# A change to a kernel

A Trainium2 kernel in Tile. Each change is traced through the code before it is run; then its result is given, and at the end why.

## The inputs

From the reference program:

~~~python
D_MODEL = 1024
BATCH = 1
SEQ = 1024
DEPTH = 1
N_META = 16
EPS = 1e-6
SSM_D_INNER = 2 * D_MODEL
SSM_HEAD_DIM = 64
SSM_HEADS = SSM_D_INNER // SSM_HEAD_DIM
SSM_GROUPS = 4
SSM_STATE = 128
SSM_CONV = 4
SSM_CHUNK = 128
SSM_CONV_DIM = SSM_D_INNER + 2 * SSM_GROUPS * SSM_STATE
MLA_HEADS = 8
MLA_Q_LORA = D_MODEL // 2
MLA_KV_LORA = D_MODEL // 4
MLA_NOPE = 128
MLA_ROPE = 64
MLA_V = 128
ROPE_THETA = 10000.0
Q_BLOCK = 128
D_FF = 4 * D_MODEL
IN_SPLITS = [SSM_D_INNER, SSM_CONV_DIM, SSM_HEADS, MLA_Q_LORA, MLA_KV_LORA, MLA_ROPE, D_MODEL, D_MODEL]
IN_DIM = sum(IN_SPLITS)
kernel_name = "hybrid_ssd_mla_meta_block"
_first_inputs = setup_inputs
~~~

The reference program's inputs, by name, type and shape:

~~~text
x: float32 [1, 1024, 1024]
meta_tokens: float32 [16, 1024]
norm_mix_w: float32 [1, 1024]
w_in: float32 [1, 1024, 8032]
conv_w: float32 [1, 4, 3072]
conv_b: float32 [1, 3072]
dt_bias: float32 [1, 32]
a_log: float32 [1, 32]
d_skip: float32 [1, 32]
ssm_norm_w: float32 [1, 2048]
q_norm_w: float32 [1, 512]
kv_norm_w: float32 [1, 256]
w_uq: float32 [1, 512, 1536]
w_ukv: float32 [1, 256, 2048]
w_branch_ssm: float32 [1, 2048, 1024]
w_branch_mla: float32 [1, 1024, 1024]
w_out: float32 [1, 1024, 1024]
norm_mlp_w: float32 [1, 1024]
w_mlp_up: float32 [1, 1024, 4096]
w_mlp_down: float32 [1, 4096, 1024]
final_norm_w: float32 [1024]
~~~

## The kernel

This version passes the check below. Parts that the changes do not touch are left out, as marked.

~~~python
from contextlib import ExitStack
import numpy as np
import concourse.bass as bass
import concourse.tile as tile
from concourse import mybir
from concourse._compat import with_exitstack
from concourse.masks import make_identity
F32 = mybir.dt.float32
F32R = mybir.dt.float32r
AF = mybir.ActivationFunctionType
ALU = mybir.AluOpType
AX = mybir.AxisListType
PSUM = bass.MemoryType.PSUM
DRAM = bass.MemoryType.DRAM
P = 128
D = 1024
S = 1024
NM = 16
L = S + NM
NT = S // P
KD = D // P
EPS = 1e-6
XBC, DT0, CQ, CKV, KR, GATE = 2048, 5120, 5152, 5664, 5920, 5984
HEADS, NG, HPG = 32, 4, 8
QH, NOPE, ROPE, DV = 8, 128, 64, 128
SCALE = float((NOPE + ROPE) ** -0.5)
DFF = 4096
CH3 = [(0, 348), (348, 346), (694, 346)]
CH2 = [(0, 512), (512, 512)]
TILES = [(NM, 0)] + [(P, NM + P * i) for i in range(NT)]
@with_exitstack
def hybrid_block(ctx: ExitStack, tc: tile.TileContext, a: dict, stop: str = ""):
    nc = tc.nc
    pe, act, dve, pool, sp = nc.tensor, nc.scalar, nc.vector, nc.gpsimd, nc.sync
    def f(ap):
        return ap.bitcast(F32)
    const = ctx.enter_context(tc.tile_pool(name="const", bufs=1))
    dram = ctx.enter_context(tc.tile_pool(name="dram", bufs=1, space=DRAM))
    stage = ctx.enter_context(tc.tile_pool(name="stage", bufs=3))
    whl = ctx.enter_context(tc.tile_pool(name="whl", bufs=4))
    ident = const.tile([P, P], F32, name="ident")
    make_identity(nc, ident)
    nhalf = const.tile([P, 9], F32, name="nhalf")
    pool.memset(nhalf, -0.5)
    d_cq = dram.tile([P, 2, 4, S], F32R, name="d_cq")
    d_ckv = dram.tile([P, 2, 2, L], F32R, name="d_ckv")
    d_kr = dram.tile([P, 2, L], F32R, name="d_kr")
    d_qp = dram.tile([P, QH, S], F32R, name="d_qp")
    d_z = dram.tile([P, 16, S], F32, name="d_z")
    d_g = dram.tile([P, 16, S], F32, name="d_g")
    d_acs = dram.tile([NT * HEADS, P], F32, name="d_acs")
    d_y = dram.tile([P, 2, 16, S], F32R, name="d_y")
    d_o = dram.tile([P, 2, 8, S], F32R, name="d_o")
    d_m = dram.tile([P, 2, 8, S], F32R, name="d_m")
    def split_sbuf(hi, lo, src):
        act.copy(out=hi, in_=src)
        dve.tensor_tensor(out=lo, in0=src, in1=f(hi), op=ALU.subtract)
    def wunit(src, dims, hl_pool=None):
        st = stage.tile([P, 1024], F32, tag="st", name="st")
# ... lines 60 to 62 left out
        if len(src.shape) == 4:
            for k in range(dims[0]):
                sp.dma_start(out=sv[:, k], in_=src[:, k])
        else:
            sp.dma_start(out=sv if len(src.shape) == 3 else st, in_=src)
        w = (hl_pool or whl).tile([P, 2, 1024], F32R, tag="w", name="w")
        split_sbuf(w[:, 0, :], w[:, 1, :], st)
        return [w[:, j, :].rearrange(pat, **kw) for j in (0, 1)]
    def pair_units(w_dram, col, nk=8):
        us = [
            wunit(w_dram[4 * P * q : 4 * P * (q + 1), col : col + 256].rearrange("(k p) c -> p k c", p=P), (4, 256))
            for q in range(nk // 4)
        ]
        return lambda j, k: [u[:, k % 4, j * P : (j + 1) * P] for u in us[k // 4]]
    def single_unit(w_dram, col):
        u = wunit(w_dram[:, col : col + P].rearrange("(k p) c -> p k c", p=P), (8, P))
        return lambda j, k: [v[:, k, :] for v in u]
    def mm(out, l, r, start, stop):
        pe.matmul(out=out, lhsT=l, rhs=r, start=start, stop=stop)
    def mm3(outs, wk, xk, nk):
        for c, o in enumerate(outs):
            for k in range(nk):
                wh, wl = wk(k)
                mm(o, wh, xk(0, k, c), k == 0, False)
                mm(o, wh, xk(1, k, c), False, False)
                mm(o, wl, xk(0, k, c), False, k == nk - 1)
    def split_psum(hi, lo, ps):
        act.copy(out=hi, in_=ps)
        dve.tensor_tensor(out=lo, in0=ps, in1=f(hi), op=ALU.subtract)
    def rstd(pl, ss, n, eps, tag):
        T = ss.shape[0]
        r = pl.tile([P, 1], F32, tag=tag, name=tag)
        dve.tensor_scalar(out=r[:T], in0=ss, scalar1=1.0 / n, scalar2=eps, op0=ALU.mult, op1=ALU.add)
        pool.tensor_tensor(out=r[:T], in0=r[:T], in1=nhalf[:T, 0:1], op=ALU.pow)
        return r[:T]
    rside = tc.using_default_side("right")
    with rside:
        up = ctx.enter_context(ExitStack())
        upool = up.enter_context(tc.tile_pool(name="upool", bufs=1, reuse_waits="tile"))
        uT = upool.tile([P, 2, KD, L], F32R, name="uT")
    ssd = ExitStack()
    sk = ssd.enter_context(tc.tile_pool(name="sk", bufs=1))
    pmm = ssd.enter_context(tc.tile_pool(name="pmm", bufs=3, space=PSUM))
    pc = ssd.enter_context(tc.tile_pool(name="pc", bufs=5, space=PSUM))
    dtv = sk.tile([P, 9, HEADS], F32, name="dtv")
    wdec = sk.tile([P, 9, HEADS], F32, name="wdec")
    acs = sk.tile([P, 9, HEADS], F32, name="acs")
    eacs = sk.tile([P, 9, HEADS], F32, name="eacs")
    cdec = sk.tile([P, 9, HEADS], F32, name="cdec")
    tri = sk.tile([P, P], F32, name="tri")
    ones = sk.tile([P, P], F32, name="ones")
    dskip = sk.tile([P, HEADS], F32, name="dskip")
    cw = sk.tile([P, 24, 4], F32, name="cw")
    cb = sk.tile([P, 24], F32, name="cb")
    pool.memset(ones, 1.0)
    dtr = sk.tile([P, 9, HEADS], F32, name="dtr")
    krr = sk.tile([P, 9, ROPE], F32, name="krr")
    alog = sk.tile([P, HEADS], F32, name="alog")
    rope_c = sk.tile([P, 9, 32], F32, name="rope_c")
    rope_s = sk.tile([P, 9, 32], F32, name="rope_s")
    pool.memset(krr, 0.0)
    pool.memset(dtr, 0.0)
    xsp = ssd.enter_context(tc.tile_pool(name="xsp", bufs=4, reuse_waits="tile"))
    sd1 = ssd.enter_context(tc.tile_pool(name="sd1", bufs=1, reuse_waits="tile"))
    gtp = ssd.enter_context(tc.tile_pool(name="gtp", bufs=3, reuse_waits="tile"))
    raws = [sd1.tile([P, L + 3], F32, name=f"raw{j}") for j in range(2)]
    def normed(pl, dst, src, w, n, T, tag):
        ss = pl.tile([P, 1], F32, tag="ss" + tag, name="ss")
        act.activation(out=dst, in_=src, func=AF.Square, accum_out=ss[:T])
        r = rstd(pl, ss[:T], n, EPS, "r" + tag)
        dve.scalar_tensor_tensor(out=dst, in0=src, scalar=r, in1=w[:T], op0=ALU.mult, op1=ALU.mult)
    with ExitStack() as pa:
        ap1 = pa.enter_context(tc.tile_pool(name="ap1", bufs=1))
        ap2 = pa.enter_context(tc.tile_pool(name="ap2", bufs=2))
        mixw = ap1.tile([P, D], F32, name="mixw")
        kvw = ap1.tile([P, 256], F32, name="kvw")
        dtb = ap1.tile([P, HEADS], F32, name="dtb")
        t1w = ap1.tile([P, KD, 2, 352], F32R, name="t1w")
        def load_x(i):
            T, off = TILES[i]
            xt = ap2.tile([P, D], F32, tag="xt", name="xt", bufs=4)
            sp.dma_start(out=xt[:T], in_=a["meta"] if i == 0 else a["x"][off - NM : off - NM + T, :])
            return xt
        xts = {i: load_x(i) for i in range(2)}
        sp.dma_start(out=mixw, in_=a["mix_w"].partition_broadcast(P))
        for i in range(2, 4):
            xts[i] = load_x(i)
        for k0, n in ((0, 3), (3, 3), (6, 2)):
            st = stage.tile([P, 1024], F32, tag="st", name="st")
            v = st[:, : 320 * n].rearrange("p (k c) -> p k c", c=320)
            rows = a["w_in"][k0 * P : (k0 + n) * P, CKV : CKV + 320]
            sp.dma_start(out=v, in_=rows.rearrange("(k p) c -> p k c", p=P))
            split_sbuf(t1w[:, k0 : k0 + n, 0, :320], t1w[:, k0 : k0 + n, 1, :320], v)
        st = stage.tile([P, 1024], F32, tag="st", name="st")
        v = st[:, :256].rearrange("p (k c) -> p k c", k=KD)
        sp.dma_start(out=v, in_=a["w_in"][:, DT0 : DT0 + HEADS].rearrange("(k p) c -> p k c", p=P))
        split_sbuf(t1w[:, :, 0, 320:], t1w[:, :, 1, 320:], v)
        sp.dma_start(out=kvw, in_=a["kv_w"].partition_broadcast(P))
        sp.dma_start(out=dtb, in_=a["dt_bias"].partition_broadcast(P))
        sp.dma_start(out=alog, in_=a["a_log"].partition_broadcast(P))
        first_pair = pair_units(a["w_in"], XBC)
        sp.dma_start(out=tri, in_=a["tri"])
        sp.dma_start(out=dskip, in_=a["d_skip"].partition_broadcast(P))
        sp.dma_start(out=cw, in_=a["conv_w"])
        sp.dma_start(out=cb, in_=a["conv_b"])
        sp.dma_start(out=rope_c, in_=a["rope_c"])
        sp.dma_start(out=rope_s, in_=a["rope_s"])
        dve.tensor_scalar(out=cw, in0=cw, scalar1=0.5, scalar2=None, op0=ALU.mult)
        dve.tensor_scalar(out=cb, in0=cb, scalar1=0.5, scalar2=None, op0=ALU.mult)
        def transposed_u(i):
            T, off = TILES[i]
            xt = xts.pop(i)
            if i + 4 < 9:
                xts[i + 4] = load_x(i + 4)
            xn = ap2.tile([P, D], F32, tag="xn", name="xn")
            normed(ap2, xn[:T], xt[:T], mixw, D, T, "x")
            for h in range(2):
                tp = pc.tile([P, 4, P], F32, tag="c", name="tp")
                for j in range(4):
                    k = 4 * h + j
                    pe.transpose(out=tp[:, j, :T], in_=xn[:T, k * P : (k + 1) * P], identity=ident[:T, :T])
                ks = slice(4 * h, 4 * h + 4)
                split_psum(uT[:, 0, ks, off : off + T], uT[:, 1, ks, off : off + T], tp[:, :, :T])
        def keys_and_dt(i):
            T, off = TILES[i]
            pb = pc.tile([P, 512], F32, tag="c", name="pb")
            for k in range(KD):
                uh, ul = (uT[:, j, k, off : off + T] for j in (0, 1))
                for w, us in ((0, uh), (1, uh), (0, ul)):
                    first, last = k == 0 and us is uh and w == 0, k == KD - 1 and us is ul
                    mm(pb[:T, :352], us, t1w[:, k, w, :], first, last)
            dve.tensor_copy(out=krr[:T, i, :], in_=pb[:T, 256:320])
            dve.tensor_tensor(out=dtr[:T, i, :], in0=pb[:T, 320:352], in1=dtb[:T], op=ALU.add)
            ckn = ap2.tile([P, 256], F32, tag="ckn", name="ckn", bufs=1)
            normed(ap2, ckn[:T], pb[:T, :256], kvw, 256, T, "k")
            tp = pc.tile([P, 4, P], F32, tag="c", name="tp")
            for k in range(2):
                pe.transpose(out=tp[:, k, :T], in_=ckn[:T, k * P : (k + 1) * P], identity=ident[:T, :T])
            ckT = ap2.tile([P, 2, 2, P], F32R, tag="ckT", name="ckT", bufs=1)
            split_psum(ckT[:, 0, :, :T], ckT[:, 1, :, :T], tp[:, :2, :T])
            pool.dma_start(out=d_ckv[:, :, :, off : off + T], in_=ckT[:, :, :, :T])
        transposed_u(0)
        for i in range(9):
            if i < 8:
                transposed_u(i + 1)
            keys_and_dt(i)
    def steps_and_rotary_keys():
        with ExitStack() as pa:
            ap1 = pa.enter_context(tc.tile_pool(name="ap3", bufs=1, reuse_waits="tile"))
            def tmp9(tag):
                return ap1.tile([P, 9, HEADS], F32, tag=tag, name=tag)
            e, s, s2, q = (tmp9(t) for t in ("sp_e", "sp_s", "sp_s2", "sp_q"))
            dve.scalar_tensor_tensor(out=e, in0=dtr, scalar=-1.0, in1=dtr, op0=ALU.mult, op1=ALU.min)
            act.activation(out=e, in_=e, func=AF.Exp)
            dve.tensor_scalar(out=s, in0=e, scalar1=2.0, scalar2=None, op0=ALU.add)
            dve.reciprocal(out=s, in_=s)
            dve.tensor_tensor(out=s, in0=s, in1=e, op=ALU.mult)
            dve.tensor_tensor(out=s2, in0=s, in1=s, op=ALU.mult)
            dve.tensor_scalar(out=q, in0=s2, scalar1=1.0 / 15, scalar2=None, op0=ALU.mult)
            for n in (13, 11, 9, 7, 5, 3):
                dve.scalar_tensor_tensor(out=q, in0=q, scalar=1.0 / n, in1=s2, op0=ALU.add, op1=ALU.mult)
            dve.scalar_tensor_tensor(out=q, in0=q, scalar=1.0, in1=s, op0=ALU.add, op1=ALU.mult)
            dve.tensor_scalar(out=e, in0=dtr, scalar1=0.0, scalar2=None, op0=ALU.max)
            dve.scalar_tensor_tensor(out=dtv, in0=q, scalar=2.0, in1=e, op0=ALU.mult, op1=ALU.add)
            act.activation(out=alog, in_=alog, func=AF.Exp)
            dta = tmp9("sp_s")
            dve.scalar_tensor_tensor(
                out=dta, in0=dtv, scalar=-1.0, in1=alog[:, None, :].to_broadcast([P, 9, HEADS]), op0=ALU.mult, op1=ALU.mult
            )
            pt = pc.tile([P, 2, 256], F32, tag="c", name="pt")
            real = dta[:, 1:, :].rearrange("p c h -> p (c h)")
            pe.matmul(out=pt[:, 0, :], lhsT=tri, rhs=real, start=True, stop=True)
            pe.matmul(out=pt[:, 1, :], lhsT=ones, rhs=real, start=True, stop=True)
            pm = pc.tile([P, 2, HEADS], F32, tag="c", name="pm")
            pe.matmul(out=pm[:, 0, :], lhsT=tri[:NM, :], rhs=dta[:NM, 0, :], start=True, stop=True)
            pe.matmul(out=pm[:, 1, :], lhsT=ones[:NM, :], rhs=dta[:NM, 0, :], start=True, stop=True)
            ptv = pt.rearrange("p q (c h) -> p q c h", h=HEADS)
            dve.tensor_copy(out=acs[:, 1:, :], in_=ptv[:, 0])
            dve.tensor_copy(out=acs[:, 0, :], in_=pm[:, 0, :])
            act.activation(out=cdec[:, 1:, :], in_=ptv[:, 1], func=AF.Exp)
            act.activation(out=cdec[:, 0, :], in_=pm[:, 1, :], func=AF.Exp)
            dve.tensor_tensor(out=wdec[:, 1:, :], in0=ptv[:, 1], in1=acs[:, 1:, :], op=ALU.subtract)
            dve.tensor_tensor(out=wdec[:, 0, :], in0=pm[:, 1, :], in1=acs[:, 0, :], op=ALU.subtract)
            act.activation(out=wdec, in_=wdec, func=AF.Exp)
            dve.tensor_tensor(out=wdec, in0=wdec, in1=dtv, op=ALU.mult)
            act.activation(out=eacs, in_=acs, func=AF.Exp)
            pt = pc.tile([P, 2, P], F32, tag="c", name="pt2")
            for j in range(2):
                pe.transpose(out=pt[:, j, :], in_=acs[:, 1 + 4 * j : 5 + 4 * j, :].rearrange("p c h -> p (c h)"), identity=ident)
            acsT = ap1.tile([P, 2, P], F32, name="acsT")
            dve.tensor_copy(out=acsT, in_=pt)
            sp.dma_start(out=d_acs.rearrange("(j r) l -> r j l", j=2), in_=acsT)
            def t32(tag):
                return ap1.tile([P, 9, 32], F32, tag=tag, name=tag)
            kro = ap1.tile([P, 9, ROPE], F32, name="kro")
            x1, x2 = krr[:, :, :32], krr[:, :, 32:]
            w1, w2 = t32("kr1"), t32("kr2")
            dve.tensor_tensor(out=w1, in0=x1, in1=rope_c, op=ALU.mult)
            dve.tensor_tensor(out=w2, in0=x2, in1=rope_s, op=ALU.mult)
            dve.tensor_tensor(out=kro[:, :, :32], in0=w1, in1=w2, op=ALU.subtract)
            dve.tensor_tensor(out=w1, in0=x2, in1=rope_c, op=ALU.mult)
            dve.tensor_tensor(out=w2, in0=x1, in1=rope_s, op=ALU.mult)
            dve.tensor_tensor(out=kro[:, :, 32:], in0=w1, in1=w2, op=ALU.add)
            krd = ap1.tile([P, 9, 2, 2, ROPE], F32R, name="krd")
            for d in range(2):
                split_sbuf(krd[:, :, 0, d, :], krd[:, :, 1, d, :], kro)
            krT = ap1.tile([P, 2, L], F32R, name="krT")
            for j in range(2):
                for lo, hi in ((0, 1), (1, 5), (5, 9)):
                    pt = pc.tile([P, 512], F32, tag="c", name="pk")
                    o0, n = TILES[lo][1], 0
                    for i in range(lo, hi):
# ... lines 275 to 278 left out
                        n += T
                    act.copy(out=krT[:, j, o0 : o0 + n], in_=pt[:, :n])
            pool.dma_start(out=d_kr, in_=krT)
    def compressed_queries():
        with ExitStack() as pa:
            ap1 = pa.enter_context(tc.tile_pool(name="ap4", bufs=1, reuse_waits="tile"))
            ap2 = pa.enter_context(tc.tile_pool(name="ap5", bufs=1, reuse_waits="tile"))
            qw = ap1.tile([P, 512], F32, name="qw")
            sp.dma_start(out=qw, in_=a["q_w"].partition_broadcast(P))
            cqw = ap1.tile([P, KD, 2, 512], F32R, name="cqw")
            for j in range(4):
                st = stage.tile([P, 1024], F32, tag="st", name="st")
# ... lines 291 to 293 left out
                split_sbuf(cqw[:, 2 * j : 2 * j + 2, 0, :], cqw[:, 2 * j : 2 * j + 2, 1, :], v)
            uq = a["w_uq"].rearrange("(k p) (h c) -> p k h c", p=P, c=NOPE + ROPE)
            wr = [wunit(uq[:, :, h0 : h0 + 4, NOPE:], (4, 4, ROPE)) for h0 in (0, 4)]
            for i in range(NT):
                ts = slice(NM + P * i, NM + P * (i + 1))
                pq = pc.tile([P, 512], F32, tag="c", name="pq")
                for k in range(KD):
                    for j, w in ((0, 0), (0, 1), (1, 0)):
                        mm(pq, uT[:, j, k, ts], cqw[:, k, w, :], k == 0 and (j, w) == (0, 0), k == KD - 1 and j == 1)
                cqn = ap2.tile([P, 512], F32, tag="cqn", name="cqn")
                normed(ap2, cqn, pq, qw, 512, P, "q")
                tp = pc.tile([P, 4, P], F32, tag="c", name="tp")
                for k in range(4):
                    pe.transpose(out=tp[:, k, :], in_=cqn[:, k * P : (k + 1) * P], identity=ident)
                cqT = ap2.tile([P, 2, 4, P], F32R, tag="cqT", name="cqT")
                split_psum(cqT[:, 0], cqT[:, 1], tp)
                pool.dma_start(out=d_cq[:, :, :, P * i : P * (i + 1)], in_=cqT)
                pr = pc.tile([P, 512], F32, tag="c", name="pr")
                for q in range(2):
                    o = pr[:, 256 * q : 256 * (q + 1)]
                    for k in range(4):
                        for j, w in ((0, 0), (0, 1), (1, 0)):
                            v = wr[q][w][:, k].rearrange("p h c -> p (h c)")
                            mm(o, cqT[:, j, k, :], v, k == 0 and (j, w) == (0, 0), k == 3 and j == 1)
                v = pr.rearrange("p (h c) -> p h c", c=ROPE)
                x1, x2 = v[:, :, :32], v[:, :, 32:]
                cc = rope_c[:, i + 1, None, :].to_broadcast([P, QH, 32])
                sn = rope_s[:, i + 1, None, :].to_broadcast([P, QH, 32])
                qr = ap2.tile([P, QH, ROPE], F32, tag="qr", name="qr")
                for o, op, x, y in ((0, ALU.subtract, x1, x2), (32, ALU.add, x2, x1)):
                    t = [ap2.tile([P, QH, 32], F32, tag=f"rt{n}", name="rt") for n in range(2)]
# ... lines 325 to 327 left out
                qs = ap2.tile([P, QH, 2, ROPE], F32R, tag="qs", name="qs")
                split_sbuf(qs[:, :, 0, :], qs[:, :, 1, :], qr)
                qT = ap2.tile([P, QH, P], F32R, tag="qT", name="qT")
                for q in range(2):
                    pt = pc.tile([P, 4, P], F32, tag="c", name="pqt")
                    for h in range(4):
                        pe.transpose(out=pt[:, h], in_=f(qs[:, 4 * q + h]).rearrange("p j c -> p (j c)"), identity=ident)
                    act.copy(out=qT[:, 4 * q : 4 * q + 4, :], in_=pt)
                pool.dma_start(out=d_qp[:, :, P * i : P * (i + 1)], in_=qT)
    for r in raws:
        dve.memset(r[:, :3], 0.0)
    nraw = [0]
    def u3(h, k, c):
        o, n = CH3[c]
        return uT[:, h, k, o : o + n]
    def u2(h, k, c):
        o, n = CH2[c]
        return uT[:, h, k, NM + o : NM + o + n]
    def conv_tile(ct, wk):
        ps = [pmm.tile([P, 512], F32, tag="mm", name="px") for _ in CH3]
# ... lines 348 to 350 left out
        for p, (o, n) in zip(ps, CH3):
            act.copy(out=raw[:, 3 + o : 3 + o + n], in_=p[:, :n])
        xs = xpool.tile([P, L], F32, tag="xs", name="xs")
        dve.tensor_scalar(
            out=xs, in0=raw[:, 3:], scalar1=cw[:, ct, 3:4], scalar2=cb[:, ct : ct + 1], op0=ALU.mult, op1=ALU.add
        )
        for k in range(3):
            dve.scalar_tensor_tensor(
                out=xs, in0=raw[:, k : k + L], scalar=cw[:, ct, k : k + 1], in1=xs, op0=ALU.mult, op1=ALU.add
            )
        act.activation(out=raw[:, 3:], in_=xs, func=AF.Tanh)
        dve.scalar_tensor_tensor(out=xs, in0=raw[:, 3:], scalar=1.0, in1=xs, op0=ALU.add, op1=ALU.mult)
        return xs
    def conv_x(g, first=None):
        xs = []
        for j in range(2):
            ws = first if first and j == 0 else pair_units(a["w_in"], XBC + 512 * g + 256 * j)
            for t in range(2):
                xs.append(conv_tile(4 * g + 2 * j + t, lambda k: ws(t, k)))
        return xs
    def conv_bc(g):
        xs = []
        for j in range(2):
            ws = single_unit(a["w_in"], XBC + 2048 + 512 * j + P * g)
            xs.append(conv_tile(16 + 4 * j + g, lambda k: ws(0, k)))
        return xs
    def gate_pair(col, ft, dst, silu):
        ws = pair_units(a["w_in"], col)
        for t in range(2):
            ps = [pmm.tile([P, 512], F32, tag="mm", name="pg") for _ in CH2]
            mm3(ps, lambda k: ws(t, k), u2, KD)
            for p, (o, n) in zip(ps, CH2):
                gt = gtp.tile([P, 512], F32, tag="gt", name="gt")
                act.activation(out=gt, in_=p, func=AF.Tanh, scale=0.5)
                if silu:
                    dve.scalar_tensor_tensor(out=gt, in0=gt, scalar=1.0, in1=p, op0=ALU.add, op1=ALU.mult)
                sp.dma_start(out=dst[:, ft + t, o : o + n], in_=gt)
    def heads(ap):
        return ap.rearrange("p (h q) -> p h q", q=64)
    def core_group(g, xs):
        hs = slice(HPG * g, HPG * (g + 1))
        def over(t, i, T):
            return t[:T, i, hs].unsqueeze(2).to_broadcast([T, HPG, 64])
        wrow = sd2.tile([P, 512], F32, tag="wrow", name="wrow", bufs=1)
        sp.dma_start(out=wrow, in_=a["ssm_w"][512 * g : 512 * (g + 1)].partition_broadcast(P))
        prev = None
        for i in range(9):
            T, off = TILES[i]
            cols = slice(off, off + T)
            px = pc.tile([P, 512], F32, tag="c", name="px")
            for t in range(4):
                pe.transpose(out=px[:T, t * P : (t + 1) * P], in_=xs[t][:, cols], identity=ident)
            pb = pc.tile([P, 2, P], F32, tag="c", name="pb")
# ... lines 404 to 407 left out
            if i < 8:
                bt = sd2.tile([P, P], F32, tag="bt", name="bt")
                act.copy(out=bt[:T], in_=pb[:T, 0, :])
                xw = sd2.tile([P, 512], F32, tag="xw", name="xw")
                dve.tensor_tensor(out=heads(xw[:T]), in0=xh, in1=over(wdec, i, T), op=ALU.mult)
            if i:
                c = i - 1
                cm = sd2.tile([P, P], F32, tag="cm", name="cm")
                dve.tensor_tensor(out=cm, in0=pb[:, 1, :], in1=tri, op=ALU.mult)
                xd = sd2.tile([P, 512], F32, tag="xd", name="xd")
                dve.tensor_tensor(out=heads(xd), in0=xh, in1=over(dtv, i, T), op=ALU.mult)
                y = sd2.tile([P, 512], F32, tag="y", name="y")
                dve.tensor_tensor(
                    out=heads(y), in0=xh, in1=dskip[:, hs].unsqueeze(2).to_broadcast([P, HPG, 64]), op=ALU.mult
                )
                m = sd2.tile([P, HPG, P], F32, tag="m", name="m")
                row = d_acs[HEADS * c + HPG * g : HEADS * c + HPG * (g + 1)].rearrange("h l -> (h l)")
                sp.dma_start(out=m.rearrange("p h l -> p (h l)"), in_=row.partition_broadcast(P))
                for h in range(HPG):
                    dve.tensor_scalar(
                        out=m[:, h, :],
                        in0=m[:, h, :],
                        scalar1=acs[:, i, HPG * g + h : HPG * g + h + 1],
                        scalar2=0.0,
                        op0=ALU.subtract,
                        op1=ALU.min,
                    )
                act.activation(out=m, in_=m, func=AF.Exp)
                dve.tensor_tensor(out=m, in0=m, in1=cm[:, None, :].to_broadcast([P, HPG, P]), op=ALU.mult)
                po = pc.tile([P, 512], F32, tag="c", name="po")
                pe.matmul(out=po, lhsT=xs[5][:, cols], rhs=prev, start=True, stop=True)
                pd = pc.tile([P, 512], F32, tag="c", name="pd")
                for h in range(HPG):
                    pe.matmul(
                        out=pd[:, 64 * h : 64 * (h + 1)], lhsT=m[:, h, :], rhs=xd[:, 64 * h : 64 * (h + 1)], start=True, stop=True
                    )
            if i < 8:
                pst = pc.tile([P, 512], F32, tag="c", name="pst")
                pe.matmul(out=pst, lhsT=bt[:T], rhs=xw[:T], start=True, stop=True)
                nxt = sd2.tile([P, 512], F32, tag="prev", name="prev")
                if i:
                    pool.tensor_tensor(out=heads(nxt), in0=heads(prev), in1=over(cdec, i, P), op=ALU.mult)
                    dve.tensor_tensor(out=nxt, in0=nxt, in1=pst, op=ALU.add)
                else:
                    dve.tensor_copy(out=nxt, in_=pst)
            if i:
                y2 = sd2.tile([P, 512], F32, tag="y2", name="y2", bufs=1)
                dve.tensor_tensor(out=heads(y2), in0=heads(po), in1=over(eacs, i, P), op=ALU.mult)
                dve.tensor_tensor(out=y, in0=y, in1=y2, op=ALU.add)
                dve.tensor_tensor(out=y, in0=y, in1=pd, op=ALU.add)
                sz = sd2.tile([P, 4, P], F32, tag="sz", name="sz")
                sp.dma_start(out=sz, in_=d_z[:, 4 * g : 4 * g + 4, P * c : P * (c + 1)])
                pz = pc.tile([P, 512], F32, tag="c", name="pz")
# ... lines 461 to 465 left out
                ss = sd2.tile([P, 1], F32, tag="ssy", name="ssy")
                act.activation(out=y2, in_=y, func=AF.Square, accum_out=ss)
                r = rstd(sd2, ss, 512, 4.0 * EPS, "ry")
                dve.scalar_tensor_tensor(out=y, in0=y, scalar=r, in1=wrow, op0=ALU.mult, op1=ALU.mult)
                py = pc.tile([P, 4, P], F32, tag="c", name="py")
                for t in range(4):
                    pe.transpose(out=py[:, t, :], in_=y[:, t * P : (t + 1) * P], identity=ident)
                yT = sd2.tile([P, 2, 4, P], F32R, tag="yT", name="yT", bufs=1)
                split_psum(yT[:, 0], yT[:, 1], py)
                pool.dma_start(out=d_y[:, :, 4 * g : 4 * g + 4, P * c : P * (c + 1)], in_=yT)
            prev = nxt
    def z_group(g):
        for j in range(2):
            gate_pair(512 * g + 256 * j, 4 * g + 2 * j, d_z, True)
    def z_group(g):
        for j in range(2):
            gate_pair(512 * g + 256 * j, 4 * g + 2 * j, d_z, True)
    def gate_tiles(j0, j1):
        for j in range(j0, j1):
            gate_pair(GATE + 256 * j, 2 * j, d_g, False)
    xpools = [xsp]
    compressed_queries()
    xs = conv_x(0, first_pair)
    z_group(0)
    z_group(1)
    steps_and_rotary_keys()
    xpools.append(ssd.enter_context(tc.tile_pool(name="xsp2", bufs=4, reuse_waits="tile")))
    sd2 = ssd.enter_context(tc.tile_pool(name="sd2", bufs=2, reuse_waits="tile"))
    xs += conv_bc(0)
    fill = ((0, 1), (1, 2), (2, 5), (5, 8))
    for g in range(NG):
        core_group(g, xs)
        if g + 2 < NG:
            z_group(g + 2)
        gate_tiles(*fill[g])
        if g + 1 < NG:
            xs = conv_x(g + 1) + conv_bc(g + 1)
    ssd.close()
    up.close()
    if stop == "D":
        return
    with ExitStack() as at:
        a1 = at.enter_context(tc.tile_pool(name="at1", bufs=1, reuse_waits="tile"))
        a2 = at.enter_context(tc.tile_pool(name="at2", bufs=2, reuse_waits="tile"))
        psc = at.enter_context(tc.tile_pool(name="psc", bufs=2, space=PSUM, reuse_waits="tile"))
        pst = at.enter_context(tc.tile_pool(name="pst", bufs=3, space=PSUM, reuse_waits="tile"))
        pso = at.enter_context(tc.tile_pool(name="pso", bufs=1, space=PSUM, reuse_waits="tile"))
        ckv = a1.tile([P, 2, 2, L], F32R, name="ckv")
        kr = a1.tile([P, 2, L], F32R, name="kr")
        cq = a1.tile([P, 2, 4, S], F32R, name="cq")
        causal = a1.tile([P, L], F32, name="causal")
        pool.dma_start(out=cq, in_=d_cq)
        pool.dma_start(out=ckv, in_=d_ckv)
        pool.dma_start(out=kr, in_=d_kr)
        pool.memset(causal[:, : L - P], 0.0)
        sp.dma_start(out=causal[:, L - P :], in_=a["causal"])
        uq = a["w_uq"].rearrange("(k p) (h c) -> p k h c", p=P, c=NOPE + ROPE)
        ukv = a["w_ukv"].rearrange("(k p) (h c) -> p k h c", p=P, c=NOPE + DV)
        def pbank(name):
            return pst.tile([P, 512], F32, tag="t", name=name)
        def values(wu, hh):
            vt = a1.tile([P, 2, 9, 2 * DV], F32R, tag="vt", name="vt")
            for i, (T, off) in enumerate(TILES):
                ps = pbank("pv")
                out = ps[:T, : 2 * DV]
                for k in range(2):
                    w = [u[:, k, hh : hh + 2, :].rearrange("p h c -> p (h c)") for u in wu]
                    xh, xl = (ckv[:, j, k, off : off + T] for j in (0, 1))
                    mm(out, xh, w[0], k == 0, False)
# ... lines 535 to 538 left out
        def head_qk(wq, j, wk, hh):
            qn = a2.tile([P, 2, S], F32R, tag="qn", name="qn")
            for c in range(2):
                ps = pbank("pq")
                mm3([ps], lambda k: [u[:, k, j, :] for u in wq], lambda h, k, _: cq[:, h, k, 512 * c : 512 * (c + 1)], 4)
                cs = slice(512 * c, 512 * (c + 1))
                split_psum(qn[:, 0, cs], qn[:, 1, cs], ps)
            kn = a2.tile([P, 2, L], F32R, tag="kn", name="kn")
            for o, n in CH3:
                ps = pbank("pk")
                mm3([ps[:, :n]], lambda k: [u[:, k, hh, :] for u in wk], lambda h, k, _: ckv[:, h, k, o : o + n], 2)
                split_psum(kn[:, 0, o : o + n], kn[:, 1, o : o + n], ps[:, :n])
            return qn, kn
        def probabilities(i, qn, kn, qpe):
            w = NM + P * (i + 1)
            sc = psc.tile([P, 1024], F32, tag="sc", name="sc")
            o = 248 if i == 3 else 0
            parts = [(sc[:, o : o + min(w, 1024)], 0, min(w, 1024))]
            if w > 1024:
                parts.append((pbank("sx")[:, : w - 1024], 1024, w - 1024))
            chunks = []
            for ap, k0, n in parts:
                cut = 264 if i == 3 else 512
                chunks += [(ap[:, q : min(q + cut, n)], k0 + q, min(cut, n - q)) for q in range(0, n, cut)]
            ts = slice(P * i, P * (i + 1))
            steps = [(qn[:, 0, ts], kn, 0), (qn[:, 0, ts], kn, 1), (qn[:, 1, ts], kn, 0), (qpe[:, ts], kr, 0), (qpe[:, ts], kr, 1)]
            for n, (q, ks, j) in enumerate(steps):
                for ap, k0, kw in chunks:
                    mm(ap, q, ks[:, j, k0 : k0 + kw], n == 0, n == len(steps) - 1)
            nm = a2.tile([P, 2], F32, tag="nm", name="nm")
            sm = a2.tile([P, 2], F32, tag="sm", name="sm")
            pr = a2.tile([P, L], F32, tag="pr", name="pr", bufs=4)
            for n, (ap, k0, kw) in enumerate(parts):
                dve.tensor_tensor_reduce(
                    out=pr[:, k0 : k0 + kw],
                    in0=ap,
                    in1=causal[:, L - w + k0 : L - w + k0 + kw],
                    scale=-SCALE,
                    scalar=nm[:, n - 1 : n] if n else 3e38,
                    op0=ALU.add,
                    op1=ALU.min,
                    accum_out=nm[:, n : n + 1],
                )
            n = len(parts) - 1
            act.activation(
                out=pr[:, :w], in_=pr[:, :w], func=AF.Exp, bias=nm[:, n : n + 1], scale=-1.0, accum_out=sm[:, 0:1]
            )
            dve.reciprocal(out=sm[:, 1:2], in_=sm[:, 0:1])
            dve.tensor_scalar(out=pr[:, :w], in0=pr[:, :w], scalar1=sm[:, 1:2], scalar2=None, op0=ALU.mult)
            return pr
        def weighted_values(h, b, prs, vt, hv):
            out = pso.tile([P, 256], F32, tag="o", name="po")
            vs = slice(DV * hv, DV * (hv + 1))
            for g in [[-1]] + [[kt, kt + 1] for kt in range(0, 2 * b + 2, 2)]:
                T = P if g[0] >= 0 else NM
                pt, pieces, n = pbank("pp"), [], 0
                for kt in g:
                    c0 = NM + P * kt if kt >= 0 else 0
                    i0 = max(2 * b, kt)
                    pieces.append((kt, n, P * (i0 - 2 * b)))
                    for i in range(i0, 2 * b + 2):
                        pe.transpose(out=pt[:T, n : n + P], in_=prs[i - 2 * b][:, c0 : c0 + T], identity=ident)
                        n += P
                pT = a2.tile([P, 2, 512], F32R, tag="pT", name="pT", bufs=3)
                split_psum(pT[:T, 0, :n], pT[:T, 1, :n], pt[:T, :n])
                for kt, p0, q0 in pieces:
                    ps = slice(p0, p0 + 256 - q0)
                    vh, vl = (vt[:T, z, kt + 1, vs] for z in (0, 1))
                    mm(out[:, q0:], vh, pT[:T, 0, ps], kt < 0, False)
                    mm(out[:, q0:], vh, pT[:T, 1, ps], False, False)
                    mm(out[:, q0:], vl, pT[:T, 0, ps], False, kt == 2 * b + 1)
            oT = a2.tile([P, 2, 256], F32R, tag="oT", name="oT", bufs=1)
            split_psum(oT[:, 0], oT[:, 1], out)
            pool.dma_start(out=d_o[:, :, h, 256 * b : 256 * (b + 1)], in_=oT)
        shared = {}
        def project(h):
            if h % 4 == 0:
                shared["wk"] = wunit(ukv[:, :, h : h + 4, :NOPE], (2, 4, NOPE))
                shared["wv"] = wunit(ukv[:, :, h : h + 4, NOPE:], (2, 4, DV))
            if h % 2 == 0:
                shared["wq"] = wunit(uq[:, :, h : h + 2, :NOPE], (4, 2, NOPE))
            return head_qk(shared["wq"], h % 2, shared["wk"], h % 4)
        heads_in = {0: project(0)}
        waiting = None
        for h in range(QH):
            qk = heads_in.pop(h)
            qpe = a2.tile([P, S], F32R, tag="qpe", name="qpe")
            pool.dma_start(out=qpe, in_=d_qp[:, h, :])
            for b in range(4):
                prs = [probabilities(i, *qk, qpe) for i in (2 * b, 2 * b + 1)]
# ... lines 629 to 638 left out
    hp = ctx.enter_context(tc.tile_pool(name="hp", bufs=1, reuse_waits="tile"))
    pq = ctx.enter_context(tc.tile_pool(name="pq", bufs=4, space=PSUM, reuse_waits="tile"))
    pf = ctx.enter_context(tc.tile_pool(name="pf", bufs=4, space=PSUM, reuse_waits="tile"))
    res = [hp.tile([P, 4, D], F32, name="res0")]
    with ExitStack() as br:
        with tc.using_default_side("right"):
            mt_pool = br.enter_context(tc.tile_pool(name="mt", bufs=4, reuse_waits="tile"))
            m2 = br.enter_context(tc.tile_pool(name="m2", bufs=2, reuse_waits="tile"))
            ring_stack = br.enter_context(ExitStack())
            ring = ring_stack.enter_context(tc.tile_pool(name="ring", bufs=3, reuse_waits="tile"))
        def mix_half(t):
            cs = slice(512 * t, 512 * (t + 1))
            xs = []
            for src, k0 in ((d_y, 0), (d_y, 8), (d_o, 0)):
                r = ring.tile([P, 2, 8, 512], F32R, tag="ring", name="ring")
                pool.dma_start(out=r, in_=src[:, :, k0 : k0 + 8, cs])
                xs.append(r)
            for m in range(0, 8, 2):
                outs = []
                for w, ys in ((a["w_bs"], xs[:2]), (a["w_bm"], xs[2:])):
                    ps = [pq.tile([P, 512], F32, tag="q", name="pbr") for _ in range(2)]
# ... lines 660 to 672 left out
                for jm in range(2):
                    gs = []
                    for b in range(2):
                        g = m2.tile([P, 512], F32, tag=f"g{b}", name="g")
                        sp.dma_start(out=g, in_=d_g[:, 8 * b + m + jm, cs])
                        dve.scalar_tensor_tensor(out=g, in0=g, scalar=1.0, in1=outs[b][jm], op0=ALU.add, op1=ALU.mult)
                        gs.append(g)
                    pool.tensor_tensor(out=gs[0], in0=gs[0], in1=gs[1], op=ALU.add)
                    mx = m2.tile([P, 2, 512], F32R, tag="mix", name="mix", bufs=1)
                    act.activation(out=mx[:, 0], in_=gs[0], func=AF.Copy, scale=0.5)
                    dve.scalar_tensor_tensor(out=mx[:, 1], in0=gs[0], scalar=0.5, in1=f(mx[:, 0]), op0=ALU.mult, op1=ALU.subtract)
                    pool.dma_start(out=d_m[:, :, m + jm, cs], in_=mx)
        def out_half(t):
            mts = []
            for i in range(4 * t, 4 * t + 4):
                mt = mt_pool.tile([P, 2, 8, P], F32R, tag="mt", name="mt")
                pool.dma_start(out=mt, in_=d_m[:, :, :, P * i : P * (i + 1)])
                mts.append(mt)
            for c in range(2):
                cs = slice(512 * c, 512 * (c + 1))
                ps = [pf.tile([P, 512], F32, tag="f", name="pout") for _ in range(4)]
# ... lines 694 to 710 left out
        hp1 = ctx.enter_context(tc.tile_pool(name="hp1", bufs=1, reuse_waits="tile"))
        res.append(hp1.tile([P, 4, D], F32, name="res1"))
        out_half(1)
    if stop == "F":
        d_h = dram.tile([P, NT, D], F32, name="d_h")
# ... lines 716 to 718 left out
    vp = ctx.enter_context(tc.tile_pool(name="vp", bufs=1, reuse_waits="tile"))
    wup = ctx.enter_context(tc.tile_pool(name="wup", bufs=2, reuse_waits="tile"))
    hidp = ctx.enter_context(tc.tile_pool(name="hidp", bufs=4, reuse_waits="tile"))
    ep = ctx.enter_context(tc.tile_pool(name="ep", bufs=2, reuse_waits="tile"))
    vT = [vp.tile([P, 2, KD, 512], F32R, name=f"vT{t}") for t in range(2)]
    row = vp.tile([P, D], F32, name="row")
    sp.dma_start(out=row, in_=a["mlp_w"].partition_broadcast(P))
    def scaled_rows(i):
        v = ep.tile([P, D], F32, tag="v", name="v", bufs=1)
        ss = ep.tile([P, 1], F32, tag="ss", name="ss")
        act.activation(out=v, in_=res[i // 4][:, i % 4, :], func=AF.Square, accum_out=ss)
        r = rstd(ep, ss, D, EPS, "rv")
        dve.scalar_tensor_tensor(out=v, in0=res[i // 4][:, i % 4, :], scalar=r, in1=row, op0=ALU.mult, op1=ALU.mult)
        return v
    for i in range(NT):
        v = scaled_rows(i)
        for h in range(2):
            tp = pf.tile([P, 4, P], F32, tag="f", name="tpv")
# ... lines 737 to 741 left out
    def up_pair(ft):
# ... lines 743 to 747 left out
        for t in range(2):
            ps = [pq.tile([P, 512], F32, tag="q", name="pu") for _ in range(2)]
            mm3(ps, lambda k: [u[:, k % 4, t * P : (t + 1) * P] for u in us[k // 4]], lambda h, k, c: vT[c][:, h, k, :], KD)
            hid = hidp.tile([P, 2, S], F32R, tag="hid", name="hid")
            for c, p in enumerate(ps):
                cs = slice(512 * c, 512 * (c + 1))
                r = ep.tile([P, 512], F32, tag="r", name="r")
# ... lines 755 to 760 left out
    for b in range(DFF // 512):
        hids = up_pair(4 * b) + up_pair(4 * b + 2)
        wd = [wunit(a["w_down"][P * (4 * b + k) : P * (4 * b + k + 1), :], (2, 512)) for k in range(4)]
        for i in range(NT):
            ps = [pf.tile([P, 512], F32, tag="f", name="pdn") for _ in range(2)]
# ... lines 766 to 780 left out
    def by_tile(t):
        o = np.zeros((P, 9, 32), np.float32)
        for i, (T, off) in enumerate(TILES):
            o[:T, i] = t[off : off + T]
        return o
    i = np.arange(P)
    return {
        "rope_c": by_tile(np.cos(ang)),
        "rope_s": by_tile(np.sin(ang)),
# ... lines 790 to 793 left out
    def n(name):
        v = np.ascontiguousarray(inputs[name])
        return v[0] if v.shape[0] == 1 else v
    def cols(v):
        return np.ascontiguousarray(v.reshape(v.shape[:-1] + (v.shape[-1] // P, P)).T)
# ... lines 799 to 822 left out
def kernel(**inputs):
# ... lines 824 to 827 left out
    for name, v in arrays(inputs).items():
        maps[f"in_{name}"] = v
        aps[name] = nc.dram_tensor(f"in_{name}", v.shape, mybir.dt.from_np(v.dtype), kind="ExternalInput").ap()
    aps["out"] = nc.dram_tensor("out_0", (S, D), F32, kind="ExternalOutput").ap()
# ... lines 832 to 836 left out
~~~

## The check

Each version is built for the chip and then run in the instruction-level simulator with its race detector on. The run must end, and the outputs must be finite and agree with the reference within bounds. A version can fail by a data race, a semaphore race, a deadlock, NaN or inf, wrong values, a read of memory that it has not written, or a refusal by the build. The simulator fills memory that was never written with NaN and refuses most reads of bytes that still belong to an earlier tile. Tile gives a tile its slot at its first write; tiles of one tag take their slots in the order in which the code first writes them, while other ready work may be reordered; a deadlock over slots is found when the kernel is built. The race detector takes semaphore waits and drains, with what follows from them, as order. Queue order serves between TensorE's matmuls and transposes, except in the row-tile case below; on another engine it does not order a compute instruction's write after an earlier compute instruction's read, whatever the distance. It also counts as data races, when nothing orders them, two engines on one PSUM bank and 32-partition quadrant, reads included; two matmuls from different row tiles of one tiling mode into one bank and quadrant; and two Pool instructions in which different Q7 cores both read or both write the same 16 partitions, the cores being counted from each operand's start partition. A wait on an engine's compute instruction covers its earlier compute instructions. Most reads of SBUF or PSUM bytes last written under another tensor's name are refused, padding included.

## Change 1, to the kernel above

~~~diff
--- before.py
+++ after.py
@@ -206,6 +206,7 @@
             if i < 8:
                 transposed_u(i + 1)
             keys_and_dt(i)
+    nacs = acs
     def steps_and_rotary_keys():
         with ExitStack() as pa:
             ap1 = pa.enter_context(tc.tile_pool(name="ap3", bufs=1, reuse_waits="tile"))
@@ -249,6 +250,7 @@
             pt = pc.tile([P, 2, P], F32, tag="c", name="pt2")
             for j in range(2):
                 pe.transpose(out=pt[:, j, :], in_=acs[:, 1 + 4 * j : 5 + 4 * j, :].rearrange("p c h -> p (c h)"), identity=ident)
+            dve.tensor_scalar(out=nacs, in0=acs, scalar1=-1.0, scalar2=None, op0=ALU.mult)
             acsT = ap1.tile([P, 2, P], F32, name="acsT")
             dve.tensor_copy(out=acsT, in_=pt)
             sp.dma_start(out=d_acs.rearrange("(j r) l -> r j l", j=2), in_=acsT)
@@ -424,16 +426,11 @@
                 row = d_acs[HEADS * c + HPG * g : HEADS * c + HPG * (g + 1)].rearrange("h l -> (h l)")
                 sp.dma_start(out=m.rearrange("p h l -> p (h l)"), in_=row.partition_broadcast(P))
                 for h in range(HPG):
-                    dve.tensor_scalar(
-                        out=m[:, h, :],
-                        in0=m[:, h, :],
-                        scalar1=acs[:, i, HPG * g + h : HPG * g + h + 1],
-                        scalar2=0.0,
-                        op0=ALU.subtract,
-                        op1=ALU.min,
-                    )
-                act.activation(out=m, in_=m, func=AF.Exp)
-                dve.tensor_tensor(out=m, in0=m, in1=cm[:, None, :].to_broadcast([P, HPG, P]), op=ALU.mult)
+                    hh = HPG * g + h
+                    act.activation(out=m[:, h, :], in_=m[:, h, :], func=AF.Exp, bias=nacs[:, i, hh : hh + 1])
+                dve.scalar_tensor_tensor(
+                    out=m, in0=m, scalar=1.0, in1=cm[:, None, :].to_broadcast([P, HPG, P]), op0=ALU.min, op1=ALU.mult
+                )
                 po = pc.tile([P, 512], F32, tag="c", name="po")
                 pe.matmul(out=po, lhsT=xs[5][:, cols], rhs=prev, start=True, stop=True)
                 pd = pc.tile([P, 512], F32, tag="c", name="pd")
~~~

### Trace

**Step 1. The hunks.**
- Hunk 1: `nacs = acs`. A second Python name for the `sk` tile `acs`, shape [P, 9, 32] F32. No tile, tag or byte is added.
- Hunk 2: one VectorE `tensor_scalar` with `out=nacs, in0=acs` and factor -1.0, placed after the two transposes into `pt2` and before the copy to `acsT`.
- Hunk 3: in `core_group`, eight VectorE subtract/min instructions and one whole-tile Exp become eight ScalarE Exps with `bias=nacs[:, i, hh : hh + 1]`. The mask multiply becomes `scalar_tensor_tensor` with min 1.0, then multiply. It touches `m` (tag "m", 2 slots), `cm` and `acs`. No PSUM tile or manual semaphore is altered.

**Step 2. Does negating in place destroy values that are still needed?**
`nacs` and `acs` are the same bytes. The writers before the new line are `dve.tensor_copy(out=acs[:, 1:, :], in_=ptv[:, 0])` and `dve.tensor_copy(out=acs[:, 0, :], in_=pm[:, 0, :])`, which fill all 9 columns on 128 partitions; the matmul into `pm[:, 0, :]` uses `lhsT=tri[:NM, :]`, whose 128 columns give 128 output rows.

The printed readers before the new line are:
- the two `wdec` subtractions on VectorE;
- `act.activation(out=eacs, in_=acs, func=AF.Exp)`;
- two transposes, columns 1 to 4 for j=0 and 5 to 8 for j=1.

All of them precede the negation in the code. Lines 275 to 278 sit in the rotary key loop and are left out. `acsT` is copied from `pt`, which the transposes filled with positive sums, so `d_acs` also holds positive sums. The sign is right at each printed reader.

**Step 3. What orders the negation against those reads?**
The eacs activation is on ScalarE, the transposes are on TensorE, and the negation is on VectorE. Queue order does not help across engines. All the accesses name one tile, `acs`, through ordinary instructions outside any critical section, so the read-then-write dependences are recorded by Tile and turned into waits. The alias does not hide them, because it is the same tile object.

The earlier VectorE reads in the `wdec` subtractions come before a VectorE write of the same bytes, and that dependence is tracked too. The negation reads and writes the same addresses element for element. The Trainium skill's SBUF and VectorE pages warn of partial overlap in a two-port mode; here the overlap is exact, so each port rewrites only elements that it has itself read.

Can the wait close a cycle? The negation waits for the transposes, and they wait for the `acs` copies. Neither needs `acsT` or anything later. No cycle follows.

**Step 4. Are the new reads in `core_group` written first, under that name?**
`steps_and_rotary_keys()` is called before the first `core_group(0, xs)`. The bias column for g=0, i=1, h=0 is `nacs[:, 1, 0:1]`; for g=1, i=4, h=3 it is column 11; for g=3, i=8, h=7 it is column 31 of 32. All lie within [P, 9, 32]. Column group 0 is never used, since the block is under `if i:`.

The writer is the negation, and the wait is Tile's read-after-write dependence. Since `acs` is the only tile of its tag in `sk`, a pool that lives until `ssd.close()`, its slot is not reused meanwhile. `hh` is local here and is read directly, so no late-bound closure can change it.

**Step 5. Are the operands legal?**
An activation with a [P, 1] F32 SBUF bias is the form that the Trainium skill's ScalarE page describes: `func(scale * in + bias)`, the affine being one fused multiply-add. `m[:, h, :]` is 128 F32 elements in SBUF, in place.

The `scalar_tensor_tensor` has SBUF tensors `m` and `cm`, both starting at partition 0, so both inputs lie in one quadrant. The broadcast `cm[:, None, :].to_broadcast([P, HPG, P])` is the operand of the old multiply, and its shape [128, 8, 128] matches `m`. The immediate 1.0 is fp32. Nothing is in PSUM, so no bank conflict is added.

**Step 6. The hand-over of `m`.**
For c=0 the SP DMA writes `m`, then ScalarE rewrites the eight slices h=0..7 of 128 elements, which together cover all 1024. VectorE reads all of them and rewrites, then eight matmuls read `m[:, h, :]`. The c=1 trip takes the second slot; c=2 reuses the first after the last matmul of c=0; c=7 takes the second. The accessors are DMA, ScalarE, VectorE and TensorE, each ordered by tile dependences. The removed VectorE step took its implied waits with it, but the Exp now depends directly on the DMA write. No race is left.

**Step 7. Is the value the same where the mask is one?**
Before: exp(min(acs_l - acs_s, 0)) * cm. After: min(exp(acs_l - acs_s), 1) * cm. Exp is increasing with exp(0)=1, so the two expressions are equal up to rounding. The affine rounds once, as the old subtraction did. `dta` carries factor -1.0 against a positive step and exp(alog), so acs falls with position, and for l >= s the argument is at most 0. The values agree.

**Step 8. What happens for l < s, where the argument is positive?**
The clamp now follows the Exp, so the Exp sees acs_l - acs_s unclamped. Across 128 rows this may reach 127 steps of |dta|, and above about 88.7 the fp32 Exp gives +inf. The inputs' `a_log` and `dt_bias` values are not printed, so overflow can be neither established nor excluded.

Suppose m[s, l] = +inf. Then min(inf, 1.0) = 1.0, and the multiply sees 1.0 times `cm`. `cm` is `pb` times `tri`, zero there if `tri` masks l < s, and the product is 0. The min precedes the multiply in `op0=ALU.min, op1=ALU.mult`, so inf * 0 is never formed. No NaN arises, and `pd` receives finite operands.

An intermediate infinity in `m` would live only between two instructions. The stated condition binds the outputs, which stay finite; a check that refuses inf in an intermediate tile would turn this into a failure.

**Step 9. The left-out lines.**
Lines 404 to 407 and 461 to 465 of `core_group` are left out; a use of positive `acs` there cannot be seen and is not assumed.

**Step 10. Weighing.**
No race, deadlock, space growth or illegal operand follows. The riskiest new access is the in-place negation of `acs`; it is closed by its place after `act.activation(out=eacs, in_=acs, ...)` and both transposes, with Tile's waits on them. The remaining doubt is a transient overflow of the unclamped Exp, absorbed by `op0=ALU.min` before the multiply. The forecast is a pass, with inf on the way as the main alternative.

Verdict before the run: it passes the check (chance of passing: 56 in 100).

### Result

The version produced NaN or inf.

~~~text
NonfiniteError: dt.float32@m_2718_set:[[1024, 128], [1, 128]]_acted has 5973 nonfinite elements, 36.456298828125%
~~~

## Trying a fix

Step 8 found this fault. 5973 of the 16384 elements of one [128, 128] slice of `m`, 36.456%, are nonfinite in the `acted` output, before `op0=ALU.min` can help. A repair must bound the argument by 0 before Exp, while keeping `bias=nacs`.

~~~diff
--- before.py
+++ after.py
@@ -426,7 +426,10 @@
                 row = d_acs[HEADS * c + HPG * g : HEADS * c + HPG * (g + 1)].rearrange("h l -> (h l)")
                 sp.dma_start(out=m.rearrange("p h l -> p (h l)"), in_=row.partition_broadcast(P))
+                dve.scalar_tensor_tensor(
+                    out=m, in0=m, scalar=-1.0, in1=nacs[:, i, hs].unsqueeze(2).to_broadcast([P, HPG, P]), op0=ALU.mult, op1=ALU.max
+                )
                 for h in range(HPG):
                     hh = HPG * g + h
-                    act.activation(out=m[:, h, :], in_=m[:, h, :], func=AF.Exp, bias=nacs[:, i, hh : hh + 1])
+                    act.activation(out=m[:, h, :], in_=m[:, h, :], func=AF.Exp, bias=nacs[:, i, hh : hh + 1], scale=-1.0)
                 dve.scalar_tensor_tensor(
                     out=m, in0=m, scalar=1.0, in1=cm[:, None, :].to_broadcast([P, HPG, P]), op0=ALU.min, op1=ALU.mult
~~~

The new instruction leaves max(-acs_l, -acs_s) in `m`. With `scale=-1.0` and the bias -acs_s, Exp sees min(acs_l, acs_s) - acs_s, never above 0, with the old rounding. No tile or byte is added, and Tile orders the DMA, VectorE and ScalarE accesses of `m`. The remaining risks are a use of positive `acs` in left-out lines 404 to 407 or 461 to 465, and a fault that the early stop hid. Both look small. Chance of passing: 88 in 100.

The patched version passed the check.

The run confirms that the patched version passes the check with the in-place negation kept; it was not run on a chip. The patch cures the fault: Exp's argument is bounded before Exp. It adds one whole-tile VectorE instruction over `m` per chunk, while the eight biased Exps stay. The bound of 0 is stricter than the fault needs: with the later min kept, any bound at or above 0 and below the overflow point of Exp would serve. `op0=ALU.min` is kept but hardly needed. The forecast's "positive `acs`" should read un-negated: those sums are at most 0.

## Why change 1 failed

The rule is the check's and the message's: inf in an activation's own result (`acted`) fails, even when the outputs would be finite. Before the change these lines were protected by their order: `op0=ALU.subtract`, then `op1=ALU.min` with `scalar2=0.0`, and only then Exp, over the masked half as well.

On a chip `op0=ALU.min` would turn +inf into 1.0 before multiplying by a zero of `cm`, so by the code only the checker objects; not run.

The trace in hindsight. Step 8 found the real place and then discounted it: "The stated condition binds the outputs, which stay finite". The check also lists "NaN or inf" among the failures without limiting it to the outputs, and a transient infinity counted.

Step 8 also left overflow open because `a_log` and `dt_bias` are not printed. Their values are indeed unseen, but the printed code gave strong warning: the old `op1=ALU.min` with `scalar2=0.0` stood before the Exp, and a sum over 127 steps needs only about 0.7 per step to pass 88.7.

Step 10 repeated the error by calling the overflow absorbed and ranking the in-place negation of `acs` as the riskiest access, though it kept inf on the way as the main alternative. The conclusion of steps 2 and 3 on that alias stands: the patched version keeps the alias and passes.

Step 2's "positive sums" is false, however: `dta` carries the factor -1.0, so the sums in `pt` and `d_acs` are not negated but are at most 0, as step 7 itself implies. The overlap warning that step 3 uses is the one on the VectorE page.

To carry over. When a change moves a clamp from before an Exp to after it, evaluate the Exp over the masked half too: an overflow there fails a check that refuses inf on the way, even if a later min and mask would absorb it.
